# A change to a kernel

A Trainium2 kernel in raw Bass. Each change is traced through the code before it is run; then its result is given, and at the end why.

## The inputs

From the reference program:

~~~python
D_MODEL = 1024
BATCH = 1
SEQ = 256
DEPTH = 2
CTX_LEN = 256
GRID_W = 64
RMS_EPS = 1e-6
L2_EPS = 1e-6
ROPE_THETA = 10000.0
Q_BLOCK = 128
HEAD_DIM = 64
ATTN_SCALE = HEAD_DIM ** -0.5
DIFF_HEADS = 4
DIFF_V_DIM = 2 * HEAD_DIM
GQA_Q_HEADS = 8
GQA_KV_HEADS = 2
GQA_REP = GQA_Q_HEADS // GQA_KV_HEADS
DIFF_QK_W = DIFF_HEADS * 2 * HEAD_DIM
DIFF_V_W = DIFF_HEADS * DIFF_V_DIM
GQA_Q_W = GQA_Q_HEADS * HEAD_DIM
GQA_KV_W = GQA_KV_HEADS * HEAD_DIM
ATTN_SPLIT_IDX = (DIFF_QK_W, 2 * DIFF_QK_W, 2 * DIFF_QK_W + DIFF_V_W,
                  2 * DIFF_QK_W + DIFF_V_W + GQA_Q_W,
                  2 * DIFF_QK_W + DIFF_V_W + GQA_Q_W + GQA_KV_W)
ATTN_IN_W = 2 * DIFF_QK_W + DIFF_V_W + GQA_Q_W + 2 * GQA_KV_W
ATTN_OUT_W = DIFF_V_W + GQA_Q_W
GDN_HEADS = 8
GDN_HEAD_DIM = 128
GDN_W = GDN_HEADS * GDN_HEAD_DIM
GDN_CONV_K = 4
GDN_CONV_LEFT = 2
GDN_CHUNK = 64
GDN_IN_W = 4 * GDN_W + 4 * GDN_HEADS
FFN_HIDDEN = -(-8 * D_MODEL // (3 * 256)) * 256
~~~

The reference program's inputs, by name, type and shape:

~~~text
x: float32 [1, 256, 1024]
c: float32 [1, 1024]
ctx: float32 [1, 256, 1024]
c_ctx: float32 [1024]
ada_w: float32 [2, 1024, 6144]
ada_b: float32 [2, 6144]
norm_g: float32 [2, 4, 1024]
attn_w_in: float32 [1, 1024, 2304]
attn_w_out: float32 [1, 1024, 1024]
diff_lambda: float32 [1, 4, 64]
diff_subln_g: float32 [1, 128]
gqa_qk_g: float32 [1, 2, 64]
gdn_w_in: float32 [1, 1024, 4128]
gdn_conv_w: float32 [1, 4, 3072]
gdn_a_log: float32 [1, 2, 8]
gdn_dt_bias: float32 [1, 2, 8]
gdn_norm_g: float32 [1, 128]
gdn_w_out: float32 [1, 1024, 1024]
ffn_w_gate_up: float32 [2, 1024, 5632]
ffn_w_down: float32 [2, 2816, 1024]
~~~

## The kernel

This version passes the check below. Parts that the changes do not touch are left out, as marked.

~~~python
from contextlib import ExitStack
import numpy as np
import concourse.bass as bass
from concourse import mybir
F32 = mybir.dt.float32
F32R = mybir.dt.float32r
BF16 = mybir.dt.bfloat16
ALU = mybir.AluOpType
ACT = mybir.ActivationFunctionType
AXIS_X = mybir.AxisListType.X
P = 128
D = 1024
KT = D // P
# ... lines 14 to 85 left out
GDN_STEPS = ([("ab", 0)] + [("k", h) for h in range(GH)] + [("v", h) for h in range(GH)]
             + [(kind, h) for h in range(GH) for kind in "qz"])
WHOLE_AT = 1 + 2 * GH
CONV_TILES = [s for s in GDN_STEPS if s[0] in "kvq"]
CONV_CHANNEL = {"q": 0, "k": GH, "v": 2 * GH}
DOWN_PARTS = ((0, 8), (8, 16), (16, FT))
# ... lines 92 to 113 left out
def ada_after(phase, step):
    if phase == "start":
        return list(range(16))
    pair = lambda base, m: [base + 2 * m, base + 2 * m + 1]
    if phase == "qkv" and step % 2:
        return pair(16, step // 2)
    if phase == "att" and step in ADA_UNITS:
        return pair(34, ADA_UNITS.index(step))
    if phase == "gate0" and step in ADA_GATES:
        return pair(34 + 2 * len(ADA_UNITS), ADA_GATES.index(step))
    if phase in ADA_GAPS:
        a = ADA_GAPS[phase] + sum(GAP_COUNTS[:step])
        return list(range(a, a + GAP_COUNTS[step]))
    return []
# ... lines 128 to 134 left out
    first, last = ada_edges(n)
    before = [ada_batch(n) - 1] if first and ada_batch(n) > 1 else []
# ... lines 137 to 144 left out
    for layer in range(2):
# ... lines 146 to 155 left out
def backbone(nc, x, c, ctx, c_ctx, ada_w, ada_b, norm_g, attn_w_in, attn_w_out, diff_lambda,
             diff_subln_g, gqa_qk_g, gdn_w_in, gdn_conv_w, gdn_a_log, gdn_dt_bias, gdn_norm_g,
             gdn_w_out, ffn_w_gate_up, ffn_w_down, tables, out):
    with ExitStack() as stack:
# ... lines 160 to 164 left out
        def place(name, shape, dtype=F32):
# ... lines 166 to 169 left out
        N_RAW, N_SPLIT = 8, 3
        xT = place("xT", [KT, T])
        H_BASE = top[0]
        h_both = place("h_both", [2, KT, T], F32R)
        h_hi, h_lo = h_both[:, 0], h_both[:, 1]
        W_BASE = top[0]
        h_work = at("h_work", [KT, T], F32, H_BASE + KT * T * 4)
# ... lines 177 to 180 left out
        BIG = top[0]
# ... lines 182 to 191 left out
        gates = place("gates", [13, 4, 2 * GH])
# ... lines 193 to 207 left out
        ident, ones = tab[:, C_IDENT:C_IDENT + P], tab[:, C_ONES:C_ONES + P]
# ... lines 209 to 216 left out
        act_hi = at("act_hi", [FT, T], F32R, BIG)
        act_lo = at("act_lo", [FT, T], F32R, BIG + FT * T * 4)
# ... lines 219 to 272 left out
        pre_rstd, pre_sq, _ = norm_views("pre", BIG + 73728)
        post_views = [norm_views("post0", BIG + 73728), norm_views("post1", H_BASE + 16384),
                      norm_views("post2", BIG + 73728)]
        y_views = [at("y0", [KT, T], F32, BIG), at("y1", [KT, T], F32, H_BASE),
                   at("y2", [KT, T], F32, BIG)]
# ... lines 278 to 283 left out
        done_at = {}
        y_acc_parts, x_parts, scaled_parts = [sem("y_acc_ctx")], [sem("x_ctx_updated")], [sem("post_ctx_scaled")]
        sq_parts, pre_parts, h32_parts = [sem("pre_sq_ctx_ready")], [sem("pre_ctx_scaled")], [sem("h32_ctx_ready")]
        hi_parts, h_parts = [sem("h_hi_ctx_ready")], [sem("h_ctx_ready")]
# ... lines 288 to 296 left out
        rows_ready, mods_ready = sem("rows_ready"), sem("mods_ready")
# ... lines 298 to 300 left out
        y_acc_ready, x_updated = sem("y_acc_ready"), sem("x_updated")
# ... lines 302 to 327 left out
        if LAST_SUB < 2:
            chunks = [k for k in chunks if k[0] == "ada" or k[0] in ("qkv", "attout") or k[1] == 0]
        where = {key: n for n, key in enumerate(chunks)}
        split_chunks = [key for key in chunks if key[0] != "ada" and key[0] != "gdnout"
                        and not (key[0] == "gdn" and key[1] in "qz")]
# ... lines 333 to 338 stand in the diff
            j = (n - LATE) % (N_SPLIT + 1)
            if n in SPARE:
                slot = SPARE[n]
            elif n < LATE:
                slot = turns % N_SPLIT
# ... lines 344 to 353 left out
        def ahead(key, stop=None):
# ... lines 355 to 359 left out
        for n, key in enumerate(chunks):
# ... lines 361 to 365 left out
        def wait_product(eng, job):
            eng.wait_ge(products_done, done_at[job])
        def wait_evacuated(eng, job):
            bank, turn = turn_of[job]
            eng.wait_ge(evacuated[bank], turn)
        def release(ins, job):
            ins.then_inc(evacuated[turn_of[job][0]], 1)
        def bank(job):
            return banks[turn_of[job][0]]
        def chunk_shape(key):
            if key[0] == "down" and key[1] == 0:
                a, b = DOWN_PARTS[key[3]]
                return b - a, P
            return KT, 2 * 2 * GH if key[:2] == ("gdn", "ab") else P
        def mod_col(layer, part, k, s):
            return mods[:, layer, part, k, s:s + 1]
# ... lines 382 to 385 left out
        y_acc_parts.append(y_acc_ready)
        x_parts.append(x_updated)
        scaled_parts.append(post_scaled)
        sq_parts.append(pre_sq_ready)
        pre_parts.append(pre_scaled)
# ... lines 391 to 404 stand in the diff
            if i == 0:
                wait_evacuated(eng, ("x", k))
# ... lines 407 to 420 left out
        CONV_LEFT = 2
# ... lines 422 to 481 left out
        def core_jobs():
            jobs = [("T32", 0)]
# ... lines 484 to 494 left out
            jobs += scan_jobs(3, None, ("KS", "VN"))
            for hq in range(2):
                jobs += [("O", 3, d, hq) for d in range(2)] + [("read", 2 * hq + m) for m in range(2)]
            return jobs
        def gdn_tensor(pe, take, finish, project, project_together, project_whole, to_tokens, turn_rows):
# ... lines 500 to 510 stand in the diff
            def decays(bank_list):
                dsts = [take(("E",) + b, "extra") for b in bank_list]
                for i in range(4):
                    for (c, d, hq), dst in zip(bank_list, dsts):
# ... lines 515 to 528 left out
            FOUR = [(d, q) for q in range(2) for d in range(2)]
            def off_diagonal(half):
                jobs = [("Z32", d, half, q) for d, q in FOUR]
                dsts = [take(job, "extra") for job in jobs]
# ... lines 533 to 872 left out
        def gdn_vector(dve, link, split_to, take_mods):
# ... lines 874 to 1021 left out
            for job in core_jobs():
                kind = job[0]
                if kind == "T32":
                    half = job[1]
                    for d, q in [(d, q) for q in range(2) for d in range(2)]:
# ... lines 1027 to 1032 left out
                        if q == d:
# ... lines 1034 to 1036 left out
                            last = nc.vector.tensor_tensor(
# ... lines 1038 to 1048 left out
                elif kind == "KQ":
# ... lines 1050 to 1052 left out
                    for d in range(2):
                        decay = attn_of(c, d, hq)
                        last = nc.vector.tensor_tensor(decay, shaped_as(units(bank(job)), decay), decay, ALU.mult)
                    release(last, job)
                elif kind == "KS":
# ... lines 1058 to 1060 left out
                    for i in range(4):
                        h = 4 * hq + i
                        last = nc.vector.scalar_tensor_tensor(
# ... lines 1064 to 1066 left out
                elif kind == "S":
# ... lines 1068 to 1072 left out
                    else:
                        dve.wait_ge(state_decayed, decayed_at[s, d, hq])
                        ins = nc.vector.tensor_tensor(state[:, slots, :], units(bank(job)), state[:, slots, :], ALU.add)
                    release(ins, job)
                elif kind == "O":
# ... lines 1078 to 1082 left out
                    else:
                        wait_evacuated(dve, ("O", s - 1, 1 - d, hq))
                        ins = nc.vector.tensor_tensor(dst, dst, units(bank(job)), ALU.add)
# ... lines 1086 to 1173 left out
        def _(pe):
            jobs = [0]
            def finish(ins, job):
                jobs[0] += 1
                done_at[job] = jobs[0]
                ins.then_inc(products_done, 1)
            def take(job, ring="work"):
                b = RINGS[ring][taken[ring] % len(RINGS[ring])]
                taken[ring] += 1
                if used[b]:
                    pe.wait_ge(evacuated[b], used[b])
                used[b] += 1
                turn_of[job] = (b, used[b])
                return banks[b]
# ... lines 1188 to 1217 left out
            def three(dst, stationary, moving, kk, first, last, before=None):
                for k in kk:
                    if before:
                        before(k)
                    for a, b in ((0, 0), (0, 1), (1, 0)):
                        m = nc.tensor.matmul(dst, stationary(a, k), moving(b, k),
                                             start=(first and k == kk[0] and a == b == 0),
                                             stop=(last and k == kk[-1] and a == 1))
                return m
# ... lines 1227 to 1247 left out
            def weights(key):
                slot = weight_slots(key)
                return lambda part, k: slot[part][:, k, :]
# ... lines 1251 to 1259 left out
            def project_together(first_of, lo, keys, widths=(P, P), ring="work"):
                dsts = [take(key, ring)[0:width, lo:T] for key, width in zip(keys, widths)]
                ws = [weights(key) for key in keys]
                for k in range(KT):
                    pe.wait_ge(h_ready, first_of * KT + k + 1)
                    for key, dst, w, width in zip(keys, dsts, ws, widths):
                        for a, b in ((0, 0), (0, 1), (1, 0)):
                            m = nc.tensor.matmul(dst, w(a, k)[:, 0:width], (h_hi, h_lo)[b][:, k, lo:T],
                                                 start=(k == a == b == 0), stop=(k == KT - 1 and a == 1))
                        if k == KT - 1:
                            finish(m, key)
# ... lines 1271 to 1296 left out
            def to_tokens(job, src, ring="work"):
                width = src.shape[0]
# ... lines 1299 to 1303 left out
            def pre_norm(i):
                lo = first_token(i)
                dst = take(("pre", i), "side")
                for k in range(KT):
                    pe.wait_ge(pre_sq_ready, i * KT + k + 1)
                    m = nc.tensor.matmul(dst[:, lo:T], ones, pre_sq[:, k % 4, lo:T],
                                         start=(k == 0), stop=(k == KT - 1))
                    finish(m, ("pre_sq", i, k))
                done_at[("pre", i)] = jobs[0]
            def post_norm(i):
                lo = first_out(i)
                pe.wait_ge(y_acc_ready, (i + 1) * KT)
                dst = take(("post", i), "side")
                finish(nc.tensor.matmul(dst[:, lo:T], ones, post_views[i][2][:, lo:T],
                                        start=True, stop=True), ("post", i))
            def attention_out():
                def heads_there(k):
                    pe.wait_ge(o_hi_ready, k + 1)
# ... lines 1322 to 1369 stand in the diff
                together = [("gate", layer, n) for n in range(3 if layer else HELD)]
                if layer:
# ... lines 1372 to 1374 left out
                for n in range(1, 2 * FT):
# ... lines 1376 to 1381 left out
                    ada(ada_after(f"gate{layer}", n))
                    if layer and n in LATE_AT:
                        turn_late(TURNED_LATE[3 + LATE_AT.index(n)])
# ... lines 1385 to 1391 stand in the diff
                        def hidden_there(k):
                            pe.wait_ge(act_hi_ready, k + 1)
                            pe.wait_ge(act_lo_ready, k + 1)
                        last = three(dst, lambda p, k: w(p, k - a), lambda p, k: (act_hi, act_lo)[p][:, k, :],
# ... lines 1396 to 1401 stand in the diff
                    pe.wait_ge(diag_ready, 1)
                    m = nc.tensor.matmul(dst, ones, gate_diag[:, 4 * job[1]:4 * job[1] + 4, :], start=True, stop=True)
# ... lines 1404 to 1410 left out
            def down_by_token():
                for half in range(2):
                    dsts = [take(("z", half, t)) for t in range(LAT // P)]
                    def add(t, k, w, a, b):
                        return nc.tensor.matmul(dsts[t], (late_hi, late_lo)[a][:, k, t * P:(t + 1) * P], w[b][:, k % 2, :],
                                                start=(k == a == b == 0), stop=(k == FT - 1 and a == 1))
# ... lines 1417 to 1513 left out
            for n in range(len(ATT_UNITS) + TURN_LAG + 2):
# ... lines 1515 to 1521 left out
                if n in SUBLN_AT:
                    h = SUBLN_AT.index(n)
                    wait_evacuated(pe, ("o", h))
                    finish(nc.tensor.matmul(take(("o_stat", h)), ones, o_sq, start=True, stop=True),
# ... lines 1526 to 1537 stand in the diff
                pre_norm(3)
                for job in TURNED_LATE[:3]:
# ... lines 1540 to 1542 left out
        def _(act):
# ... lines 1544 to 1549 left out
            def split_to(n):
                while splits[0] <= n:
                    m = splits[0]
                    key = split_chunks[m]
                    if hi_before(m) is not None:
                        wait_product(act, split_job(split_chunks[hi_before(m)]))
                    wait_raw(act, key)
                    tiles, w = chunk_shape(key)
                    nc.scalar.activation(w_hi[hi_slot(m)][:, 0:tiles, 0:w], raw_slot(key)[:, 0:tiles, 0:w],
                                         ACT.Copy).then_inc(w_hi_ready, 1)
                    splits[0] += 1
            def preload_logs():
                nc.scalar.preload_act_table_set("natural_log_exp_and_others")
            def rstd(dst, src, job, scale):
                wait_product(act, job)
                link(nc.scalar.activation(dst, src, ACT.Ln, bias=eps, scale=scale))
                release(nc.scalar.activation(dst, dst, ACT.Exp, scale=-0.5), job)
            def pre_norm(i):
                lo = first_token(i)
                layer, part = i // 2, 3 * (i % 2)
                for k in range(KT):
                    x_ready(act, i, k)
                    if k >= 4:
                        wait_product(act, ("pre_sq", i, k - 4))
                    nc.scalar.activation(pre_sq[:, k % 4, lo:T], xT[:, k, lo:T],
                                         ACT.Square).then_inc(pre_sq_ready, 1)
# ... lines 1576 to 1579 left out
                act.wait_ge(mods_ready, layer * 4 + (3 if part else 1))
                for k in range(KT + 1):
                    if k < KT:
                        act.wait_ge(pre_scaled, i * KT + k + 1)
                        for s in range(lo // CTX, 2):
                            a, b = STREAMS[s]
                            last = nc.scalar.activation(h_work[:, k, a:b], h_work[:, k, a:b],
                                                        ACT.Identity, scale=mod_col(layer, part + 1, k, s),
                                                        bias=mod_col(layer, part, k, s))
                        last.then_inc(h32_ready, 1)
                    for m in {0: [0], 1: []}.get(k, [k - 1]):
                        act.wait_ge(h32_ready, i * KT + m + 1)
# ... lines 1592 to 1667 stand in the diff
                wait_product(act, ("y", i, m))
                if m >= 2:
                    act.wait_ge(y_acc_ready, i * KT + m - 1)
                src = bank(("y", i, m))
                if m == 0:
                    act.wait_ge(mods_ready, i // 2 * 4 + (4 if i % 2 else 2))
                nc.scalar.activation(post_views[i][1][:, m % 2, lo:T], src[:, lo:T], ACT.Square)
                for s in range(lo // CTX, 2):
                    a, b = STREAMS[s]
                    last = nc.scalar.activation(y_views[i][:, m, a:b], src[:, a:b], ACT.Copy,
                                                scale=mod_col(i // 2, 3 * (i % 2) + 2, m, s))
                release(last, ("y", i, m))
            def post_norm(i):
                lo = first_out(i)
                rstd(post_views[i][0][:, lo:T], bank(("post", i))[:, lo:T], ("post", i), 1.0 / D)
# ... lines 1683 to 1686 left out
            def ffn(layer):
                i = 2 * layer + 1
                lo = first_token(i)
                for n in range(2 * FT):
# ... lines 1691 to 1693 left out
                    if layer:
# ... lines 1695 to 1699 left out
                        if n % 2:
# ... lines 1701 to 1704 left out
                            nc.scalar.activation(late_hi[:, n // 2, :], a_tmp[:, j % 2, lo:T],
                                                 ACT.Copy).then_inc(act_hi_ready, 1)
# ... lines 1707 to 1717 left out
                    else:
                        wait_evacuated(act, key)
                        nc.scalar.activation(act_hi[:, n // 2, lo:T], a_tmp[:, j % 2, lo:T],
                                             ACT.Copy).then_inc(act_hi_ready, 1)
                preload_logs()
                if layer:
                    square_by_token()
# ... lines 1725 to 1731 stand in the diff
                    if c < FT // 2 - 1:
                        continue
                    for t in range(LAT // P):
# ... lines 1735 to 1737 left out
                        if half:
                            act.wait_ge(y_bias, 1)
                            act.wait_ge(y_squared, 3 + t)
                            link(nc.scalar.activation(y_scale[:, t:t + 1], y_sums[:, 1, t:t + 1], ACT.Ln,
                                                      bias=y_rest[:, t:t + 1], scale=1.0 / D))
                            nc.scalar.activation(y_scale[:, t:t + 1], y_scale[:, t:t + 1], ACT.Exp,
                                                 scale=-0.5).then_inc(y_rstd, 1)
# ... lines 1745 to 1791 left out
            for n in range(len(ATT_UNITS) + TURN_LAG + 2):
                if n < len(ATT_UNITS):
                    tile, qb = ATT_UNITS[n]
                    for m in range(2):
# ... lines 1796 to 1799 left out
                        release(nc.scalar.activation(probs[:, n % PROB_RING, m, 0:keys_of(qb)],
                                                     bank(("s", n, m))[:, 0:keys_of(qb)], ACT.Exp,
                                                     bias=stats[:, n % 4, m:m + 1],
                                                     accum_out=stats[:, n % 4, 2 + m:3 + m]), ("s", n, m))
                if TURN_LAG < n <= len(ATT_UNITS) + TURN_LAG and ATT_UNITS[n - TURN_LAG - 1][1] == 3:
                    tile = ATT_UNITS[n - TURN_LAG - 1][0]
                    src = bank(("o", tile))
# ... lines 1807 to 1824 left out
                if n in SUBLN_AT:
                    h = SUBLN_AT.index(n)
                    rstd(o_sq, bank(("o_stat", h)), ("o_stat", h), 1.0 / P)
                if n >= SPLIT_OUT_AT:
# ... lines 1829 to 1837 stand in the diff
                pre_norm(3)
                ffn(1)
        @block.vector
        def _(dve):
# ... lines 1842 to 1847 left out
            def split_to(n):
                while splits[0] <= n:
                    m = splits[0]
                    key = split_chunks[m]
                    tiles, w = chunk_shape(key)
                    dve.wait_ge(w_hi_ready, m + 1)
                    nc.vector.tensor_tensor(w_lo[where[key] % N_RAW][:, 0:tiles, 0:w], raw_slot(key)[:, 0:tiles, 0:w],
                                            w_hi[hi_slot(m)][:, 0:tiles, 0:w].bitcast(F32),
                                            ALU.subtract).then_inc(w_lo_ready, 1)
                    splits[0] += 1
# ... lines 1858 to 1875 left out
            def ada(ids):
                for n in ids:
                    before, after = ada_turns(n)
                    for batch in before:
                        take_mods(batch)
                    if ada_edges(n)[1]:
                        rows_out(n)
                    for batch in after:
                        take_mods(batch)
# ... lines 1885 to 1893 left out
            def pre_norm(i):
                lo = first_token(i)
                split_to(split_no[FIRST_CHUNK[i]] + 1)
                wait_evacuated(dve, ("pre", i))
                for k in range(KT + AHEAD):
                    if k < KT and i:
                        scale_x(i, k)
                    if k >= AHEAD:
                        m = k - AHEAD
                        dve.wait_ge(h_hi_ready, i * KT + m + 1)
                        nc.vector.tensor_tensor(h_lo[:, m, lo:T], h_work[:, m, lo:T],
# ... lines 1905 to 1967 stand in the diff
                acc, sq = post_views[i][2][:, lo:T], post_views[i][1][:, m % 2, lo:T]
                wait_evacuated(dve, ("y", i, m))
                if m == 0:
                    nc.vector.tensor_copy(acc, sq).then_inc(y_acc_ready, 1)
                else:
                    dve.wait_ge(y_acc_ready, i * KT + m)
                    nc.vector.tensor_tensor(acc, acc, sq, ALU.add).then_inc(y_acc_ready, 1)
            def post_norm(i):
                lo = first_out(i)
                wait_evacuated(dve, ("post", i))
                for k in range(KT + 1):
                    if k < KT:
                        nc.vector.tensor_tensor(y_views[i][:, k, lo:T], y_views[i][:, k, lo:T],
                                                post_views[i][0][:, lo:T], ALU.mult).then_inc(post_scaled, 1)
                    if k:
                        dve.wait_ge(post_scaled, i * KT + k)
                        nc.vector.tensor_tensor(xT[:, k - 1, lo:T], y_views[i][:, k - 1, lo:T], xT[:, k - 1, lo:T],
                                                ALU.add).then_inc(x_updated, 1)
            def ffn(layer):
                i = 2 * layer + 1
                lo = first_token(i)
                for n in range(2 * FT):
# ... lines 1990 to 2010 left out
                    ada(ada_after(f"gate{layer}", n))
                if layer:
                    finish_by_token()
# ... lines 2014 to 2020 stand in the diff
                    split_to(ahead(("down", 1, half, c)))
# ... lines 2022 to 2028 left out
                    if half == 0:
                        nc.vector.tensor_scalar(y_rest, y_sums[:, 0, :], 1.0 / D, RMS_EPS, ALU.mult,
                                                ALU.add).then_inc(y_bias, 1)
                dve.wait_ge(y_gated_ready, 4)
                for t, half in TOKENS:
                    wait_evacuated(dve, ("xt", t, half))
                    dve.wait_ge(y_rstd, t + 1)
                    nc.vector.scalar_tensor_tensor(out=rows(out_sb[:, t], half), in0=rows(y_gated[:, t], half),
                                                   scalar=y_scale[:, t:t + 1], in1=rows(x_tok[:, t], half),
                                                   op0=ALU.mult, op1=ALU.add).then_inc(out_ready, 1)
# ... lines 2039 to 2118 left out
            for n in range(len(ATT_UNITS) + TURN_LAG + 2):
# ... lines 2120 to 2135 left out
                    split_o(h)
                if n >= SPLIT_OUT_AT:
# ... lines 2138 to 2146 stand in the diff
                    split_out(split_to, 2, m)
                    sum_y(2, m)
                post_norm(2)
                pre_norm(3)
# ... lines 2151 to 2201 left out
        def _(sp):
# ... lines 2203 to 2230 left out
            for n, key in enumerate(chunks):
# ... lines 2232 to 2249 left out
                elif key[0] == "attout":
# ... lines 2251 to 2253 left out
                    for g in range(GQA_KV):
                        src = rest[g * (KT - DIFF_HEADS) * HEAD:(g + 1) * (KT - DIFF_HEADS) * HEAD, :]
                        sp.dma_start(slot[g * HEAD:(g + 1) * HEAD, DIFF_HEADS:KT, :],
                                     src.rearrange("(r d) m -> d r m", d=HEAD)).then_inc(done, 16)
                else:
                    src = source(key)
                    dst = slot.rearrange("p (t a) m -> p t (a m)", t=2) if key[0] == "ada" or key[:2] == ("down", 1) else slot
                    sp.dma_start(dst[:, 0:src.shape[1], 0:src.shape[2]], src).then_inc(done, 16)
# ... lines 2262 to 2264 left out
                sp.dma_start(out[0, t * P:(t + 1) * P, cols], out_sb[:, t, cols]).then_inc(out_stored, 16)
            sp.wait_ge(out_stored, 16 * len(TOKENS))
# ... lines 2267 to 2272 stand in the diff
AHEAD = 3
LATE_AT, COPIED_AT = (10, 12, 14), (4, 5, 6, 12, 14, 16)
# ... lines 2275 to 2279 left out
    if key[0] in ("ada", "gate", "down", "qkv", "gdn"):
# ... lines 2281 to 2300 left out
~~~

## The check

Each version is built for the chip and then run in the instruction-level simulator with its race detector on. The run must end, and the outputs must be finite and agree with the reference within bounds. A version can fail by a data race, a semaphore race, a deadlock, NaN or inf, wrong values, a read of memory that it has not written, or a refusal by the build. The simulator fills memory that was never written with NaN and refuses most reads of bytes that still belong to an earlier tile.

## Change 1, to the kernel above

~~~diff
--- before.py
+++ after.py
@@ -333,6 +333,7 @@
         split_no = {key: n for n, key in enumerate(split_chunks)}
         LATE = split_no[("gate", 1, 0)]
         SPARE = {split_no["attout", m]: N_SPLIT + 1 + m - 3 for m in range(3, KT)}
+        SPARE.update({split_no["gdn", "k", n]: N_SPLIT - 1 + n for n in range(2, 4)})
         SPARE.update({split_no["gate", 0, n]: N_SPLIT + 1 + n - 3 for n in range(3, HELD + 2)})
         hi_slots, hi_users, last_user, turns = [], [], {}, 0
         for n in range(len(split_chunks)):
@@ -391,14 +392,16 @@
         h32_parts.append(h32_ready)
         hi_parts.append(h_hi_ready)
         h_parts.append(h_ready)
-        def part_no(i, k, s):
-            return k + 1 + (i * KT if s else 0)
-        def y_job(m, s):
-            return ("y" if s else "yc", 0, m)
-        def post_job(s):
-            return ("post" if s else "postc", 0)
-        def pre_job(s):
-            return ("pre" if s else "prec", 1)
+        def norm_no(j, k, s):
+            return (j if s else j - 1) * KT + k + 1
+        def acc_no(i, m, s):
+            return i * KT + m + 1 if s or i == 0 else KT + 1
+        def y_job(i, m, s):
+            return ("y" if s else "yc", i, m)
+        def post_job(i, s):
+            return ("post" if s else "postc", i)
+        def pre_job(j, s):
+            return ("pre" if s else "prec", j)
         def token_cols(s):
             return slice(*STREAMS[s])
         def x_ready(eng, i, k):
@@ -500,11 +503,9 @@
             def step(n):
                 kind, h = GDN_STEPS[n]
                 key = ("gdn", kind, h)
-                if n == 0:
-                    project_together(2, 0, [("gdn",) + GDN_STEPS[m] for m in range(2)], (chunk_shape(key)[1], P), "gdn")
-                elif n >= WHOLE_AT:
+                if n >= WHOLE_AT:
                     project_whole(key)
-                elif n > 1:
+                elif n >= DELTA_HELD:
                     project(key, key, 0, "gdn")
             def pick(g, row):
                 return ident[32 * g:32 * g + 32, 32 * g + row:32 * g + row + 1].to_broadcast([BLOCK, P])
@@ -1322,48 +1323,81 @@
                     pe.wait_ge(o_lo_ready, k + 1)
                 for s in range(2):
                     for m in range(KT):
-                        w = weights(("attout", m))
-                        finish(three(take(y_job(m, s))[:, token_cols(s)], w, lambda part, k: (h_hi, h_lo)[part][:, k, token_cols(s)],
-                                     range(KT), True, True, before=heads_there if m == s == 0 else None), y_job(m, s))
+                        w, job = weights(("attout", m)), y_job(0, m, s)
+                        finish(three(take(job)[:, token_cols(s)], w,
+                                     lambda part, k: (h_hi, h_lo)[part][:, k, token_cols(s)],
+                                     range(KT), True, True, before=heads_there if m == s == 0 else None), job)
                         if s and m == 0:
-                            post_part(0)
+                            post_part(0, 0)
                         if s and m == 4:
-                            pre_part(0)
-            def post_part(s):
-                pe.wait_ge(y_acc_parts[s], KT)
-                dst = take(post_job(s), "side")
-                finish(nc.tensor.matmul(dst[:, token_cols(s)], ones, post_views[0][2][:, token_cols(s)],
-                                        start=True, stop=True), post_job(s))
-            def pre_part(s):
-                dst = take(pre_job(s), "side")
+                            pre_part(1, 0)
+            def post_part(i, s):
+                pe.wait_ge(y_acc_parts[s], acc_no(i, KT - 1, s))
+                dst = take(post_job(i, s), "side")
+                finish(nc.tensor.matmul(dst[:, token_cols(s)], ones, post_views[i][2][:, token_cols(s)],
+                                        start=True, stop=True), post_job(i, s))
+            def pre_part(j, s):
+                dst = take(pre_job(j, s), "side")
                 for k in range(KT):
-                    pe.wait_ge(sq_parts[s], part_no(1, k, s))
+                    pe.wait_ge(sq_parts[s], norm_no(j, k, s))
                     m = nc.tensor.matmul(dst[:, token_cols(s)], ones, pre_sq[:, k % 4, token_cols(s)],
                                          start=(k == 0), stop=(k == KT - 1))
-                    finish(m, ("held_sq", s, k))
-                done_at[pre_job(s)] = jobs[0]
+                    finish(m, ("held_sq", j, s, k))
+                done_at[pre_job(j, s)] = jobs[0]
+            def held_step(j, dsts, ws, s, k):
+                pe.wait_ge(h_parts[s], norm_no(j, k, s))
+                for key in dsts:
+                    width = dsts[key].shape[0]
+                    for a, b in ((0, 0), (0, 1), (1, 0)):
+                        m = nc.tensor.matmul(dsts[key][:, token_cols(s)], ws[key](a, k)[:, 0:width],
+                                             (h_hi, h_lo)[b][:, k, token_cols(s)],
+                                             start=(k == a == b == 0), stop=(k == KT - 1 and a == 1))
+                    if s and k == KT - 1:
+                        finish(m, key)
             def gates_held():
                 held = [("gate", 0, n) for n in range(HELD)]
                 dsts, ws = {}, {}
-                def add(keys, s, k):
-                    pe.wait_ge(h_parts[s], part_no(1, k, s))
-                    for key in keys:
-                        for a, b in ((0, 0), (0, 1), (1, 0)):
-                            m = nc.tensor.matmul(dsts[key][:, token_cols(s)], ws[key](a, k), (h_hi, h_lo)[b][:, k, token_cols(s)],
-                                                 start=(k == a == b == 0), stop=(k == KT - 1 and a == 1))
-                        if s and k == KT - 1:
-                            finish(m, key)
                 for keys in [held[0:2]] + [[key] for key in held[2:]]:
                     for key in keys:
                         dsts[key], ws[key] = take(key), weights(key)
                     for k in range(KT):
-                        add(keys, 0, k)
+                        held_step(1, {key: dsts[key] for key in keys}, ws, 0, k)
                         if keys[0] == held[0] and k == 1:
-                            post_part(1)
+                            post_part(0, 1)
                     if keys[0] == held[HELD - 2]:
-                        pre_part(1)
+                        pre_part(1, 1)
                 for k in range(KT):
-                    add(held, 1, k)
+                    held_step(1, dsts, ws, 1, k)
+            def delta_held():
+                held = [("gdn",) + GDN_STEPS[n] for n in range(DELTA_HELD)]
+                dsts = {key: take(key, "gdn")[0:chunk_shape(key)[1]] for key in held}
+                ws = {key: weights(key) for key in held}
+                for k in range(KT):
+                    held_step(2, dsts, ws, 0, k)
+                    if k == 5:
+                        pre_part(2, 1)
+                for k in range(KT):
+                    held_step(2, dsts, ws, 1, k)
+            def last_down():
+                m = KT - 1
+                keys = [("down", 0, m, part) for part in range(len(DOWN_PARTS))]
+                ws = [weights(key) for key in keys]
+                for s in range(2):
+                    job = y_job(1, m, s)
+                    dst = take(job)[:, token_cols(s)]
+                    for part, (a, b) in enumerate(DOWN_PARTS):
+                        last = three(dst, lambda p, k: ws[part](p, k - a),
+                                     lambda p, k: (act_hi, act_lo)[p][:, k, token_cols(s)],
+                                     range(a, b), part == 0, part == len(DOWN_PARTS) - 1)
+                        finish(last, keys[part] if s else ("downc", m, part))
+                        if s and part == 0:
+                            post_part(1, 0)
+                    done_at[job] = jobs[0]
+                ada(ada_after("gap1", 0))
+                post_part(1, 1)
+                ada(ada_after("gap1", 1))
+                pre_part(2, 0)
+                ada(ada_after("gap1", 2))
             def ffn(layer):
                 i = 2 * layer + 1
                 lo = first_token(i)
@@ -1385,7 +1419,7 @@
                 if layer:
                     down_by_token()
                     return
-                for m in range(KT):
+                for m in range(KT - 1):
                     dst = take(("y", i, m))
                     for part, (a, b) in enumerate(DOWN_PARTS):
                         w = weights(("down", layer, m, part))
@@ -1396,6 +1430,7 @@
                                      range(a, b), part == 0, part == 2, before=hidden_there if m == 0 else None)
                         finish(last, ("down", layer, m, part))
                     done_at[("y", i, m)] = jobs[0]
+                last_down()
             def turn_late(job):
                 dst = take(job, "late")
                 if job[0] == "row":
@@ -1526,12 +1561,8 @@
                            ("o_stat", h))
             attention_out()
             ffn(0)
-            ada(ada_after("gap1", 0))
-            post_norm(1)
             if LAST_SUB == 3:
-                ada(ada_after("gap1", 1))
-                pre_norm(2)
-                ada(ada_after("gap1", 2))
+                delta_held()
                 gdn_tensor(pe, take, finish, project, project_together, project_whole, to_tokens, turn_rows)
                 project_gdn_out()
                 post_norm(2)
@@ -1592,76 +1623,106 @@
                         nc.scalar.activation(h_hi[:, m, lo:T], h_work[:, m, lo:T], ACT.Copy).then_inc(h_hi_ready, 1)
                     if k == KT - 3:
                         split_to(ahead(FIRST_CHUNK[i]))
-            def take_part(m, s):
-                wait_product(act, y_job(m, s))
+            def take_part(i, m, s):
+                job = y_job(i, m, s)
+                wait_product(act, job)
                 if m >= 2:
-                    act.wait_ge(y_acc_parts[s], m - 1)
-                src = bank(y_job(m, s))[:, token_cols(s)]
+                    if i == 0:
+                        act.wait_ge(y_acc_parts[s], m - 1)
+                    else:
+                        act.wait_ge(y_acc_ready, acc_no(i, m - 2, 1))
+                src = bank(job)[:, token_cols(s)]
                 if m == 0:
                     act.wait_ge(mods_ready, 2)
-                nc.scalar.activation(post_views[0][1][:, m % 2, token_cols(s)], src, ACT.Square)
-                release(nc.scalar.activation(y_views[0][:, m, token_cols(s)], src, ACT.Copy, scale=mod_col(0, 2, m, s)),
-                        y_job(m, s))
-            def post_part(s):
-                rstd(post_views[0][0][:, token_cols(s)], bank(post_job(s))[:, token_cols(s)], post_job(s), 1.0 / D)
-            def pre_part(s):
-                rstd(pre_rstd[:, token_cols(s)], bank(pre_job(s))[:, token_cols(s)], pre_job(s), 1.0 / D)
-                act.wait_ge(mods_ready, 3)
-            def square_part(k, s):
-                act.wait_ge(x_parts[s], k + 1)
+                nc.scalar.activation(post_views[i][1][:, m % 2, token_cols(s)], src, ACT.Square)
+                release(nc.scalar.activation(y_views[i][:, m, token_cols(s)], src, ACT.Copy,
+                                             scale=mod_col(0, 3 * i + 2, m, s)), job)
+            def post_part(i, s):
+                rstd(post_views[i][0][:, token_cols(s)], bank(post_job(i, s))[:, token_cols(s)], post_job(i, s), 1.0 / D)
+            def pre_part(j, s):
+                rstd(pre_rstd[:, token_cols(s)], bank(pre_job(j, s))[:, token_cols(s)], pre_job(j, s), 1.0 / D)
+                act.wait_ge(mods_ready, 3 if j == 1 else 5)
+            def square_part(j, k, s):
+                act.wait_ge(x_parts[s], (j - 1) * KT + k + 1)
                 if k >= 4:
-                    wait_product(act, ("held_sq", s, k - 4))
+                    wait_product(act, ("held_sq", j, s, k - 4))
                 nc.scalar.activation(pre_sq[:, k % 4, token_cols(s)], xT[:, k, token_cols(s)],
                                      ACT.Square).then_inc(sq_parts[s], 1)
-            def modulate_part(k, s):
-                act.wait_ge(pre_parts[s], part_no(1, k, s))
+            def modulate_part(j, k, s):
+                layer, part = j // 2, 3 * (j % 2)
+                act.wait_ge(pre_parts[s], norm_no(j, k, s))
                 nc.scalar.activation(h_work[:, k, token_cols(s)], h_work[:, k, token_cols(s)], ACT.Identity,
-                                     scale=mod_col(0, 4, k, s), bias=mod_col(0, 3, k, s)).then_inc(h32_parts[s], 1)
-            def round_part(k, s):
-                act.wait_ge(h32_parts[s], part_no(1, k, s))
-                nc.scalar.activation(h_hi[:, k, token_cols(s)], h_work[:, k, token_cols(s)], ACT.Copy).then_inc(hi_parts[s], 1)
-            def h_part(s, other):
+                                     scale=mod_col(layer, part + 1, k, s),
+                                     bias=mod_col(layer, part, k, s)).then_inc(h32_parts[s], 1)
+            def round_part(j, k, s):
+                act.wait_ge(h32_parts[s], norm_no(j, k, s))
+                nc.scalar.activation(h_hi[:, k, token_cols(s)], h_work[:, k, token_cols(s)],
+                                     ACT.Copy).then_inc(hi_parts[s], 1)
+            def h_part(j, s, other):
                 for k in range(KT + 1):
                     if k < KT:
-                        modulate_part(k, s)
+                        modulate_part(j, k, s)
                     if k:
-                        round_part(k - 1, s)
+                        round_part(j, k - 1, s)
                     other(k)
+            def down_held():
+                take_part(1, KT - 1, 0)
+                post_part(1, 0)
+                for k in range(KT):
+                    square_part(2, k, 0)
+                    if k == 3:
+                        take_part(1, KT - 1, 1)
+                    if k == 5:
+                        post_part(1, 1)
+                first = split_no["gdn", "ab", 0]
+                split_to(first + 1)
+                pre_part(2, 0)
+                def squares(k):
+                    if k < KT:
+                        square_part(2, k, 1)
+                    if k == 0:
+                        split_to(first + 2)
+                h_part(2, 0, squares)
+                pre_part(2, 1)
+                def steps(k):
+                    if k in (4, 7):
+                        split_to(first + DELTA_HELD + k // 7)
+                h_part(2, 1, steps)
             def out_held():
                 for m in range(KT):
                     split_out(split_to, 0, m)
-                    take_part(m, 0)
-                take_part(0, 1)
-                post_part(0)
-                take_part(1, 1)
+                    take_part(0, m, 0)
+                take_part(0, 0, 1)
+                post_part(0, 0)
+                take_part(0, 1, 1)
                 for k in range(3):
-                    square_part(k, 0)
-                take_part(2, 1)
+                    square_part(1, k, 0)
+                take_part(0, 2, 1)
                 for k in range(3, 4):
-                    square_part(k, 0)
+                    square_part(1, k, 0)
                 split_gate(split_to, 0)
-                take_part(3, 1)
-                take_part(4, 1)
+                take_part(0, 3, 1)
+                take_part(0, 4, 1)
                 for k in range(4, KT):
-                    square_part(k, 0)
+                    square_part(1, k, 0)
                 split_gate(split_to, 1)
-                pre_part(0)
+                pre_part(1, 0)
                 def other(k):
                     if k in (1, 4, 7):
-                        take_part(5 + k // 3, 1)
-                h_part(0, other)
+                        take_part(0, 5 + k // 3, 1)
+                h_part(1, 0, other)
                 split_gate(split_to, 2)
-                post_part(1)
+                post_part(0, 1)
                 split_gate(split_to, 3)
                 for k in range(KT):
-                    square_part(k, 1)
+                    square_part(1, k, 1)
                     if k == 3:
                         split_gate(split_to, 4)
-                pre_part(1)
+                pre_part(1, 1)
                 def gates(k):
                     if k == KT - 2:
                         split_gate(split_to, HELD)
-                h_part(1, gates)
+                h_part(1, 1, gates)
                 split_gate(split_to, HELD + 1)
             def take_y(i, m):
                 lo = first_out(i)
@@ -1725,7 +1786,9 @@
                     return
                 for m in range(KT):
                     split_to(ahead(("down", layer, m, 2), LAST_DOWN[layer]))
-                    take_y(i, m)
+                    if m < KT - 1:
+                        take_y(i, m)
+                down_held()
             def square_by_token():
                 for half, c in LAST_HALVES:
                     split_to(ahead(("down", 1, half, c)))
@@ -1829,9 +1892,7 @@
                     split_to(split_no["attout", 0] + n - SPLIT_OUT_AT)
             out_held()
             ffn(0)
-            post_norm(1)
             if LAST_SUB == 3:
-                pre_norm(2)
                 gdn_scalar(act, link, split_to, rstd, preload_logs)
                 out_project(2, "gdnout")
                 post_norm(2)
@@ -1905,63 +1966,96 @@
                                                 h_hi[:, m, lo:T].bitcast(F32), ALU.subtract).then_inc(h_ready, 1)
                         if m == KT - 4:
                             split_to(ahead(FIRST_CHUNK[i]))
-            def sum_part(m, s):
-                acc, sq = post_views[0][2][:, token_cols(s)], post_views[0][1][:, m % 2, token_cols(s)]
-                wait_evacuated(dve, y_job(m, s))
+            def sum_part(i, m, s):
+                acc, sq = post_views[i][2][:, token_cols(s)], post_views[i][1][:, m % 2, token_cols(s)]
+                wait_evacuated(dve, y_job(i, m, s))
                 if m == 0:
                     nc.vector.tensor_copy(acc, sq).then_inc(y_acc_parts[s], 1)
                 else:
-                    dve.wait_ge(y_acc_parts[s], m)
+                    if i == 0:
+                        dve.wait_ge(y_acc_parts[s], m)
+                    else:
+                        dve.wait_ge(y_acc_ready, acc_no(i, m - 1, 1))
                     nc.vector.tensor_tensor(acc, acc, sq, ALU.add).then_inc(y_acc_parts[s], 1)
-            def x_part(s, other):
-                wait_evacuated(dve, post_job(s))
+            def renorm(i, k, s):
+                nc.vector.tensor_tensor(y_views[i][:, k, token_cols(s)], y_views[i][:, k, token_cols(s)],
+                                        post_views[i][0][:, token_cols(s)], ALU.mult).then_inc(scaled_parts[s], 1)
+            def add_x(i, k, s):
+                dve.wait_ge(scaled_parts[s], i * KT + k + 1)
+                nc.vector.tensor_tensor(xT[:, k, token_cols(s)], y_views[i][:, k, token_cols(s)],
+                                        xT[:, k, token_cols(s)], ALU.add).then_inc(x_parts[s], 1)
+            def x_part(i, s, other):
+                wait_evacuated(dve, post_job(i, s))
                 for k in range(KT + 1):
                     if k < KT:
-                        nc.vector.tensor_tensor(y_views[0][:, k, token_cols(s)], y_views[0][:, k, token_cols(s)],
-                                                post_views[0][0][:, token_cols(s)], ALU.mult).then_inc(scaled_parts[s], 1)
+                        renorm(i, k, s)
                     if k:
-                        dve.wait_ge(scaled_parts[s], k)
-                        nc.vector.tensor_tensor(xT[:, k - 1, token_cols(s)], y_views[0][:, k - 1, token_cols(s)],
-                                                xT[:, k - 1, token_cols(s)], ALU.add).then_inc(x_parts[s], 1)
+                        add_x(i, k - 1, s)
                     other(k)
-            def h_part(s, other):
-                wait_evacuated(dve, pre_job(s))
+            def h_part(j, s, other):
+                wait_evacuated(dve, pre_job(j, s))
                 for k in range(KT + AHEAD):
                     if k < KT:
-                        nc.vector.tensor_tensor(h_work[:, k, token_cols(s)], xT[:, k, token_cols(s)], pre_rstd[:, token_cols(s)],
-                                                ALU.mult).then_inc(pre_parts[s], 1)
+                        nc.vector.tensor_tensor(h_work[:, k, token_cols(s)], xT[:, k, token_cols(s)],
+                                                pre_rstd[:, token_cols(s)], ALU.mult).then_inc(pre_parts[s], 1)
                     if k >= AHEAD:
                         m = k - AHEAD
-                        dve.wait_ge(hi_parts[s], part_no(1, m, s))
+                        dve.wait_ge(hi_parts[s], norm_no(j, m, s))
                         nc.vector.tensor_tensor(h_lo[:, m, token_cols(s)], h_work[:, m, token_cols(s)],
-                                                h_hi[:, m, token_cols(s)].bitcast(F32), ALU.subtract).then_inc(h_parts[s], 1)
+                                                h_hi[:, m, token_cols(s)].bitcast(F32),
+                                                ALU.subtract).then_inc(h_parts[s], 1)
                     other(k)
+            def down_held():
+                sum_part(1, KT - 1, 0)
+                def last_sum(k):
+                    if k == 4:
+                        sum_part(1, KT - 1, 1)
+                x_part(1, 0, last_sum)
+                wait_evacuated(dve, post_job(1, 1))
+                for k in range(4):
+                    renorm(1, k, 1)
+                    if k:
+                        add_x(1, k - 1, 1)
+                first = split_no["gdn", "ab", 0]
+                split_to(first + 1)
+                def updates(k):
+                    if k < 4:
+                        renorm(1, k + 4, 1)
+                    if k < 5:
+                        add_x(1, k + 3, 1)
+                    if k == 1:
+                        split_to(first + 2)
+                h_part(2, 0, updates)
+                def steps(k):
+                    if k in (6, 9):
+                        split_to(first + DELTA_HELD + k // 9)
+                h_part(2, 1, steps)
             def out_held():
                 for m in range(KT):
                     split_out(split_to, 0, m)
-                    sum_part(m, 0)
-                sum_part(0, 1)
+                    sum_part(0, m, 0)
+                sum_part(0, 0, 1)
                 def sums(k):
                     if k in (2, 5):
-                        sum_part(1 + k // 3, 1)
-                x_part(0, sums)
+                        sum_part(0, 1 + k // 3, 1)
+                x_part(0, 0, sums)
                 split_gate(split_to, 0)
-                sum_part(3, 1)
-                sum_part(4, 1)
+                sum_part(0, 3, 1)
+                sum_part(0, 4, 1)
                 split_gate(split_to, 1)
                 def more_sums(k):
                     if k in (3, 6, 9):
-                        sum_part(4 + k // 3, 1)
-                h_part(0, more_sums)
+                        sum_part(0, 4 + k // 3, 1)
+                h_part(1, 0, more_sums)
                 split_gate(split_to, 2)
                 def gates(k):
                     if k in (3, 6):
                         split_gate(split_to, 2 + k // 3)
-                x_part(1, gates)
+                x_part(0, 1, gates)
                 def last_gates(k):
                     if k == KT:
                         split_gate(split_to, HELD)
-                h_part(1, last_gates)
+                h_part(1, 1, last_gates)
                 split_gate(split_to, HELD + 1)
             def sum_y(i, m):
                 lo = first_out(i)
@@ -2014,7 +2108,9 @@
                     return
                 for m in range(KT):
                     split_to(ahead(("down", layer, m, 2), LAST_DOWN[layer]))
-                    sum_y(i, m)
+                    if m < KT - 1:
+                        sum_y(i, m)
+                down_held()
             def finish_by_token():
                 rows = lambda ap, half: ap[:, half * 512:(half + 1) * 512]
                 for half, c in LAST_HALVES:
@@ -2138,9 +2234,7 @@
                     split_to(split_no["attout", 0] + n - SPLIT_OUT_AT)
             out_held()
             ffn(0)
-            post_norm(1)
             if LAST_SUB == 3:
-                pre_norm(2)
                 ada([ADA_N - 1])
                 gdn_vector(dve, link, split_to, take_mods)
                 for m in range(KT):
@@ -2267,6 +2361,7 @@
 ROW_DMAS = 12
 EARLY_SCALES = 6
 HELD = 5
+DELTA_HELD = 3
 LATE_TABLES_AT = 19
 TURNED_SLOT, Z64_SLOT, Q_DEC_SLOT, Z_SLOT = 0, 2, 5, 7
 LAST_SUB = 3
~~~

### Trace

1. Hunks in order.
 - SPARE: the high halves of gdn k2 and k3 get slots 4 and 5.
 - Helpers: `part_no` becomes `norm_no` and `acc_no`; the job keys gain an index.
 - `gdn_tensor.step`: the first three GDN steps are no longer projected there.
 - PE: `post_part`, `pre_part` and `held_step` are generalised; `delta_held` and `last_down` are new; the down loop stops at m=6; `post_norm(1)` and `pre_norm(2)` go.
 - ACT: the part functions gain i or j; `down_held` is new.
 - DVE: the same, with `renorm` and `add_x` split out.
 - Constant `DELTA_HELD = 3`.

2. Counts. `y_acc_ctx` holds 8 after layer part i=0. `sum_part(1, 7, 0)` makes it 9, and `acc_no(1, 7, 0)` is KT+1 = 9. `y_acc_ready` holds 8, then 15 after `sum_y` for m=0..6, then 16 after `sum_part(1, 7, 1)`; `acc_no(1, 7, 1)` is 16. The sum waits use `acc_no(1, 6, 1)` = 15, and ACT's reuse of the square slot uses `acc_no(1, 5, 1)` = 14. `post_norm(2)` waits 24, which is 16+8. For j=2, `norm_no` gives 9..16 for the context stream and 17..24 for the latent stream, where `pre_norm(3)` continues from 24. The counts agree.

3. Do the aliased buffers still allow the streams to overlap? `h_work` starts at H_BASE + 8·512·4 = H_BASE+16384, where "post1" also starts; `y_views[1]` starts at H_BASE, where `h_hi` starts. A row k of `h_hi` or y1 is 2048 bytes, so columns 0:256 of one lie over columns 0:256 of the other. `h_hi[:, k, ctx]` therefore lands on y1's context columns only, already read by `add_x(1, k, 0)`: ACT's squares wait for all eight `x_parts[0]` increments before `h_part(2, 0)`. The inner layout of `norm_views` is left out, so the same statement for post1 assumes rows of T columns.
 The "pre" views at BIG+73728 lie 28672 bytes into `act_lo`, which is 14 whole rows. Given the same layout, `pre_sq` context writes during the latent down pass touch only context columns, which the s=0 pass had finished reading before `take_part(1, 7, 0)`.

4. PE accumulation in `held_step`. The s=1 pass has `start` at k=0 in the bank that holds the finished s=0 columns. The Trainium skill's PSUM page says such a matmul clears bits over the bank, not data, so the context sums stay. In `last_down` each stream has its own `take`. Nothing is lost here.

5. Start of `down_held`. ACT takes yc(1,7), runs `post_part(1, 0)`, squares k=0..3, then `take_part(1, 7, 1)`. DVE's `x_part` issues `add_x(1, 3, 0)` before `last_sum(4)`, so ACT's square 3 (x_ctx ≥ 12) is satisfied. At k=4 ACT waits `("held_sq", 2, 0, 0)`, made in PE's `pre_part(2, 0)`, after PE's `post_part(1, 1)`. That needs `y_acc_ready` 16, which `sum_part(1, 7, 1)` gives. Does `pre_part(2, 0)` find a bank? Its `take(..., "side")` would wait for ACT's release of post(1,1) at k=5 if that ring had one bank, and that would already be a cycle. The ring's size is left out; with two banks it proceeds. Left open.

6. DVE then waits post(1,1), does `renorm(1, 0..3, 1)` and `add_x(1, 0..2, 1)`; `updates` adds renorm 4..7 and `add_x` 3..7. Each is done exactly once. `mods_ready` ≥ 5 matches the old `layer * 4 + 1`.

7. Context normalisation, with the latent squares woven in. ACT's `h_part(2, 0, squares)` does, per k: `modulate_part(j, k, s)`, then `round_part(j, k - 1, s)`, then `other(k)`, which is `square_part(2, k, 1)`.
 Trip k=0: modulate 0, latent square 0 (`x_updated` ≥ 9), `split_to(first + 2)`.
 Trip k=3: modulate 3, round 2, latent square 3, filling `pre_sq` slot 3.
 Trip k=4: modulate 4, round 3, then latent square 4: `if k >= 4: wait_product(act, ("held_sq", j, s, k - 4))`, that is `("held_sq", 2, 1, 0)`.
 Who makes that product? `finish(m, ("held_sq", j, s, k))` with j=2, s=1 comes only from `pre_part(2, 1)`, and its only call is in `delta_held`: `held_step(2, dsts, ws, 0, k)` and then `if k == 5: pre_part(2, 1)`. PE must first pass `held_step` for context k=0..5.

8. Can PE reach k=5? `held_step` waits `h_parts[0]` ≥ `norm_no(2, k, 0)` = 9+k, so 14 at k=5. DVE increments `h_ctx_ready` after `h_lo` tile m, which waits `hi_parts[0]` ≥ 9+m. Tile 4 needs ACT's `round_part(2, 4, 0)`, issued on ACT's trip k=5, and tile 5 needs `round_part(2, 5, 0)`, on trip k=6. ACT stands at the end of trip k=4 with rounds 0..3 issued, so `hi_parts[0]` reaches 12 and `h_ctx_ready` reaches 12. PE passes `held_step` k=0..3 and stops at k=4, wanting 13.
 The circle: ACT waits for PE's held_sq(2,1,0); PE waits for DVE's `h_lo` context tile 4; DVE waits for ACT's round of tile 4, which sits behind ACT's wait.

9. Is there a way out? `products_done` is a running count, and its required value is that of this very job; context held steps call no `finish` (`if s and k == KT - 1`), and PE issues nothing past its blocked wait. ACT's wait is on its own in-order queue, so round 4 cannot pass it. DVE is in `h_part(2, 0)` at k=7, where m=4, and its `updates` are finished. The earlier `out_held` differs: it runs `square_part(1, k, 1)` only after all of `h_part(1, 0, other)`. No printed line breaks the circle.

10. Remaining place: spare slots 4 and 5 for k2 and k3. Their split comes in `steps` of `h_part(2, 1)`, after the stop. Whether their bytes are then free depends on lines left out.

11. Weighing. The circle of step 8 is fixed by program order on ACT, PE and DVE and holds on every schedule; the single-bank question of step 5 would only give the same kind of failure sooner. The aliasing and the slots are open only in unseen lines, and the slots come after the stop. The forecast is that the run will stop in the context part of the third normalisation, with ACT, PE and DVE waiting on one another.

Verdict before the run: it deadlocks (chance of passing: 3 in 100).

### Result

The version deadlocked.

~~~text
DeadlockException: Deadlock detected!
simulate(): machine quiescent with 55 timeline(s) still parked — deadlock:
  core 0 I-11140: parked on SemWait { wait: SyncWait { sync_type: semaphore, id: 106, ant_name: Some("h_hi_ctx_ready"), wait_mode: sem_ge_imm, wait_value: Some(13), wait_reg: None }, receive_overhead_ns: 7 }
  core 0 I-12315: parked on SemWait { wait: SyncWait { sync_type: semaphore, id: 109, ant_name: Some("evacuated0"), wait_mode: sem_ge_imm, wait_value: Some(6), wait_reg: None }, receive_overhead_ns: 8 }
  core 0 I-12861: parked on SemWait { wait: SyncWait { sync_type: semaphore, id: 108, ant_name: Some("products_done"), wait_mode: sem_ge_imm, wait_value: Some(431), wait_reg: None }, receive_overhead_ns: 0 }
[cut]
~~~

## Trying a fix

Step 8 found it: `h_hi_ctx_ready` ≥ 13 is DVE's wait for context tile 4. The message is cut; 431 and `evacuated0` ≥ 6 cannot be placed. A repair must start `pre_part(2, 1)` by context step 3, the last that needs no later round; this keeps ACT's weaving.

~~~diff
--- before.py
+++ after.py
@@ -1375,5 +1375,5 @@
                 for k in range(KT):
                     held_step(2, dsts, ws, 0, k)
-                    if k == 5:
+                    if k == 3:
                         pre_part(2, 1)
                 for k in range(KT):
~~~

Context step 3 needs round 3, which ACT issues before latent square 4. PE then enters `pre_part(2, 1)` and feeds the waits for squares 4 to 7, while DVE has no latent update behind its wait for tile 4. No count or space changes. The risk lies in what the stop hid: the size of the "gdn" ring for three held banks, the bytes of spare slots 4 and 5, and left-out code that takes over the held products. Chance of passing: 70 in 100.

The patched version passed the check.

The run confirms that the circle is gone and that the new order of PE, the gdn ring and the spare slots pass the check; the patched version was not run on a chip. The patch cures the fault. PE's context steps 4 and 5 no longer stand ahead of the latent sums: they follow `pre_part(2, 1)`, and so wait for all eight latent squares. The three `take` calls on the "gdn" ring come before context step 0, so the stop did not hide them; the cut message only does not show where PE stood. "A repair must start" is too strong: ACT could run its latent squares after `h_part(2, 0, ...)`, losing its weaving.

## Why change 1 failed

The deciding rule is that a wait holds the later instructions of its queue. The Trainium skill's page "TensorE: Matmul & The Clock Gate" states strict FIFO for ScalarE and VectorE and program-order matmuls, so a chip would likely hang too (not run).

`pre_part` also stood in the passing kernel, where the latent squares followed the whole of `h_part(0, other)`; that order protected it.

The trace in hindsight. Steps 7 and 8 decided it. Step 8's `hi_parts[0]` ≥ 9+m gives 13 at tile 4; the 13 that step 8 writes out is PE's, on `h_ctx_ready`. The counts of step 2, the 14 rows of step 3 and DVE's k=7 in step 9 hold when recounted.

The first result settles step 5's open question. DVE had passed its wait for ACT's release of `pre_part(2, 0)`, so the side ring did not block there. Steps 3 and 5 rested partly on left-out lines (the `norm_views` layout, the ring), and step 10 on the spare slots. The patched version keeps those slots and that aliasing, so neither is a fault in the check.

To carry over. When work of one stream is woven into another stream's loop and reuses the slots of a ring, find where each slot's consumer stands in its own engine's order. Check that nothing it depends on, directly or through another engine, is issued by the waiting engine after the wait, in the same trip or a later one.
